# A change to a kernel

A Trainium2 kernel in Tile for eight cores. Each change is traced through the code before it is run; then its result is given, and at the end why.

## The inputs

From the reference program:

~~~python
D_MODEL = 1024
BATCH = 1
SEQ = 512
DEPTH = 1
LRU_WIDTH = 512
LRU_BLOCKS = 8
LRU_BLOCK_DIM = LRU_WIDTH // LRU_BLOCKS
LRU_CONV = 4
LRU_C = 8.0
N_HEADS = 8
HEAD_DIM = 64
ATT_WIDTH = N_HEADS * HEAD_DIM
MIX_WIDTH = LRU_WIDTH + ATT_WIDTH
IN_WIDTH = 2 * LRU_WIDTH + 3 * ATT_WIDTH
MOBA_BLOCK = 256
MOBA_TOPK = 3
Q_CHUNK = 32
D_FF = 3072
FFN_CONV = 3
PLE_DIM = 256
EPS = 1e-6
NEG = -1e30
kernel_name = "hymba_rglru_moba_convffn_ple"
_drawn_inputs = setup_float32
def setup_float32(seed: int = 0) -> dict:
    key = jax.random.key(0)
    ks = jax.random.split(key, 24)
    f32 = jnp.float32
    def nrm(k, shape, scale):
        return jax.random.normal(k, shape, f32) * scale
    def gain(k, shape):
        return 1.0 + 0.05 * jax.random.normal(k, shape, f32)
    u = jax.random.uniform(ks[9], (DEPTH, LRU_WIDTH), f32, 0.9, 0.999)
    a0 = u ** (1.0 / LRU_C)
    lru_lambda = jnp.log(a0) - jnp.log1p(-a0)
    return {
        "x": nrm(ks[0], (BATCH, SEQ, D_MODEL), 1.0),
        "p": nrm(ks[1], (DEPTH, BATCH, SEQ, PLE_DIM), 1.0),
        "ln_mix": gain(ks[2], (DEPTH, D_MODEL)),
        "w_in": nrm(ks[3], (DEPTH, D_MODEL, IN_WIDTH), D_MODEL ** -0.5),
        "conv_w": nrm(ks[4], (DEPTH, LRU_CONV, LRU_WIDTH), LRU_CONV ** -0.5),
        "conv_b": nrm(ks[5], (DEPTH, LRU_WIDTH), 0.01),
        "gate_a_w": nrm(ks[6], (DEPTH, LRU_BLOCKS, LRU_BLOCK_DIM, LRU_BLOCK_DIM), LRU_BLOCK_DIM ** -0.5),
        "gate_a_b": nrm(ks[7], (DEPTH, LRU_WIDTH), 0.01),
        "gate_x_w": nrm(ks[8], (DEPTH, LRU_BLOCKS, LRU_BLOCK_DIM, LRU_BLOCK_DIM), LRU_BLOCK_DIM ** -0.5),
        "gate_x_b": nrm(ks[10], (DEPTH, LRU_WIDTH), 0.01),
        "lru_lambda": lru_lambda,
        "q_gain": gain(ks[11], (DEPTH, HEAD_DIM)),
        "k_gain": gain(ks[12], (DEPTH, HEAD_DIM)),
        "w_out": nrm(ks[13], (DEPTH, MIX_WIDTH, D_MODEL), MIX_WIDTH ** -0.5),
        "ln_ffn": gain(ks[14], (DEPTH, D_MODEL)),
        "w_up": nrm(ks[15], (DEPTH, D_MODEL, 2 * D_FF), D_MODEL ** -0.5),
        "ffn_conv_w": nrm(ks[16], (DEPTH, FFN_CONV, D_FF), FFN_CONV ** -0.5),
        "ffn_conv_b": nrm(ks[17], (DEPTH, D_FF), 0.01),
        "w_down": nrm(ks[18], (DEPTH, D_FF, D_MODEL), D_FF ** -0.5),
        "ln_ple": gain(ks[19], (DEPTH, D_MODEL)),
        "w_ple_gate": nrm(ks[20], (DEPTH, D_MODEL, D_MODEL), D_MODEL ** -0.5),
        "w_ple_proj": nrm(ks[21], (DEPTH, PLE_DIM, D_MODEL), PLE_DIM ** -0.5),
    }
def setup_float32(seed=0):
    import zlib
    import numpy as np
    out = dict(_drawn_inputs(seed))
    spreads = {}
    factors = {'gate_a_b': 64.0,
     'gate_x_b': 60.922,
     'q_gain': 6.474,
     'k_gain': 7.162,
     'ffn_conv_b': 8.0,
     'ln_ple': 7.356,
     'conv_b': 2.798}
    for name, (base, spread) in spreads.items():
        noise = np.random.default_rng([zlib.crc32(name.encode()), seed]).standard_normal(out[name].shape)
        drawn = base * np.exp(spread * noise) if base else spread * noise
        out[name] = __import__('jax').numpy.asarray(drawn.astype(out[name].dtype))
    for name, factor in factors.items():
        out[name] = (out[name] * factor).astype(out[name].dtype)
    return out
def setup_inputs():
    return {k: jnp.asarray(v).astype(jnp.bfloat16) for k, v in setup_float32(0).items()}
~~~

## The kernel

This version passes the check below.

~~~python
import numpy as np
from concourse import mybir
import concourse.bass as bass
A = mybir.ActivationFunctionType
O = mybir.AluOpType
BF = mybir.dt.bfloat16
HF = mybir.dt.float16
F32 = mybir.dt.float32
AX = mybir.AxisListType
ET = mybir.EngineType
ALL = ("core_a", "core_b", "hbm")
GROUPS = [list(range(8))]
EPS = 1e-6
NEG = -1e30
def input_shard_spec():
    return {
        "p": (None, None, ALL, None),
        "conv_w": (None, None, ALL),
        "conv_b": (None, ALL),
        "gate_a_w": (None, ALL, None, None),
        "gate_a_b": (None, ALL),
        "gate_x_w": (None, ALL, None, None),
        "gate_x_b": (None, ALL),
        "lru_lambda": (None, ALL),
        "ffn_conv_w": (None, None, ALL),
        "ffn_conv_b": (None, ALL),
        "w_down": (None, ALL, None),
    }
def kernel(tc, ins, outs):
    nc = tc.nc
    pid = nc.sync.partition_id()
    with tc.sbuf_pool(name="sb", bufs=1) as sb, tc.psum_pool(name="ps", bufs=1) as pp:
        with tc.manual_schedule(engines={ET.PE, ET.Activation, ET.DVE, ET.Pool, ET.SP}):
            body(tc, ins, outs, sb, pp, pid)
def body(tc, ins, outs, sb, pp, pid):
    nc = tc.nc
    V, S, G, T, SP = nc.vector, nc.scalar, nc.gpsimd, nc.tensor, nc.sync
    out = outs[0]
    sync = mybir.DependencyInfo(mybir.DependencyClass.Sync, mybir.DependencyReason.SCHED_ONLY)
    def st(shape, dt, name, **kw):
        return sb.tile(shape, dt, name=name, **kw)
    def wk(name, dt=F32):
        return pp.tile([128, 512 if dt == F32 else 1024], dt, name=name, tag="wk", bufs=7)
    def after(ins_, dep):
        tc.add_manual_dep(ins_.ins, dep.ins.name, sync, reason="pace")
    x = ins["x"][0]
    xt = [st([128, 1024], BF, f"x{i}", tag=f"x{i}") for i in range(4)]
    wi = st([128, 8, 5, 64], BF, "wi")
    wsrc = ins["w_in"][0].rearrange("(k p) (g n) -> p k g n", p=128, g=5)
    def loadx(i):
        SP.dma_start(out=xt[i][:], in_=x[i * 128:(i + 1) * 128, :])
    def loadw(g):
        SP.dma_start(out=wi[:, :, g, :], in_=wsrc[:, :, g, bass.ds(pid * 64, 64)])
    loadx(0)
    loadx(1)
    loadx(2)
    loadw(2)
    loadw(3)
    loadx(3)
    loadw(0)
    loadw(1)
    loadw(4)
    grow = st([8, 128], BF, "grow")
    prow = st([28, 128], BF, "prow")
    pr = st([64, 140], BF, "pr")
    S.dma_start(out=grow[:], in_=ins["ln_mix"][0].rearrange("(k p) -> k p", p=128))
    S.preload_act_table_set("natural_log_exp_and_others")
    S.dma_start(out=pr[:, 131:132], in_=ins["lru_lambda"][0].unsqueeze(1))
    S.dma_start(out=pr[:, 134:138], in_=ins["conv_w"][0].rearrange("j c -> c j"))
    S.dma_start(out=pr[:, 132:133], in_=ins["q_gain"][0].unsqueeze(1))
    ident = st([128, 128], BF, "ident")
    G.memset(ident[:], 0.0)
    G.affine_select(out=ident[:], in_=ident[:], compare_op=O.not_equal, fill=1.0, base=0,
                    pattern=[[-1, 128]], channel_multiplier=1)
    G.dma_start(out=pr[:, 133:134], in_=ins["k_gain"][0].unsqueeze(1))
    G.dma_start(out=pr[:, 128:129], in_=ins["gate_a_b"][0].unsqueeze(1))
    G.dma_start(out=pr[:, 129:130], in_=ins["gate_x_b"][0].unsqueeze(1))
    G.dma_start(out=pr[:, 130:131], in_=ins["conv_b"][0].unsqueeze(1))
    G.dma_start(out=pr[:, 0:64], in_=ins["gate_a_w"][0, 0])
    G.dma_start(out=pr[:, 64:128], in_=ins["gate_x_w"][0, 0])
    zt = st([128, 512], BF, "zt")
    V.memset(zt[:], 0.0)
    mhalf = st([128, 1], F32, "mhalf")
    V.memset(mhalf[:], -0.5)
    blk = st([128, 128], BF, "blk")
    V.memset(blk[:], 0.0)
    V.memset(blk[0:64, 0:64], 1.0 / 64)
    V.memset(blk[64:128, 64:128], 1.0 / 64)
    onesd = st([128, 128], BF, "onesd")
    V.memset(onesd[:], 1.0 / 1024)
    onesb = st([128, 128], BF, "onesb")
    V.memset(onesb[:], 1.0)
    epst = st([128, 1], F32, "epst")
    V.memset(epst[:], EPS)
    tiny = st([128, 1], F32, "tiny")
    V.memset(tiny[:], 1e-18)
    lnhalf = st([128, 1], F32, "lnhalf")
    V.memset(lnhalf[:], float(np.log(0.5)))
    gwr = st([128, 128], BF, "gwr")
    gwi = st([128, 128], BF, "gwi")
    V.memset(gwr[:], 0.0)
    V.memset(gwi[:], 0.0)
    dz = st([64, 4, 192], BF, "dz")
    V.memset(dz[:], 0.0)
    xl = st([64, 515], HF, "xl")
    V.memset(xl[:, 0:3], 0.0)
    qa = st([65, 512], HF, "qa")
    ka = st([65, 512], HF, "ka")
    V.memset(qa[64:65, :], 1.0)
    identh = st([128, 128], HF, "identh")
    V.tensor_copy(identh[:], ident[:])
    ii2 = st([64, 128], BF, "ii2")
    V.tensor_copy(ii2[:, 0:64], ident[0:64, 0:64])
    V.tensor_copy(ii2[:, 64:128], ident[0:64, 0:64])
    sl = 2.0 ** -np.arange(1, 9, dtype=np.float64)
    tab = (sl[:, None] * (np.arange(512)[None, :] - 256)).astype(np.float16)
    tabd = nc.inline_tensor(tab, name="alibi")
    SP.dma_start(out=ka[64:65, :], in_=tabd[bass.ds(pid, 1), :])
    xo = st([64, 1024], BF, "xo")
    SP.dma_start(out=xo[:], in_=x[bass.ds(pid * 64, 64), :])
    po_ = st([64, 256], BF, "po_")
    SP.dma_start(out=po_[:], in_=ins["p"][0, 0])
    wo = st([128, 8, 1024], BF, "wo")
    wou = ins["w_out"][0].rearrange("(h r p) n -> h p r n", h=2, p=64)
    for r in (0, 1):
        for h in (0, 1):
            SP.dma_start(out=wo[64 * h:64 * h + 64, 4 * r:4 * r + 4, :], in_=wou[h, :, 4 * r:4 * r + 4, :])
    wu = st([128, 8, 2, 384], BF, "wu")
    wus = ins["w_up"][0].rearrange("(k p) (g n) -> p k g n", p=128, g=2)
    for g in (0, 1):
        SP.dma_start(out=wu[:, :, g, :], in_=wus[:, :, g, bass.ds(pid * 384, 384)])
    jt = pp.tile([128, 512], F32, name="jt", tag="jt", bufs=1)
    def warm(n):
        for _ in range(n):
            T.matmul(jt[:], zt[:, 0:128], zt[:], start=True, stop=True)
    ss = st([128, 4], F32, "ss")
    msx = st([128, 4], F32, "msx")
    rsx = st([128, 4], F32, "rsx")
    epx = st([128, 4], F32, "epx")
    dg = st([128, 4, 128], HF, "dg")
    dge = st([128, 4, 128], BF, "dge")
    uT = st([128, 8, 512], HF, "uT", tag="uT")
    junk = st([128, 1024], BF, "junk")
    plg, pqk, pv = wk("plg"), wk("pqk"), wk("pv")
    gmix = st([128, 8], F32, "gmix")
    def square(i):
        c = slice(i, i + 1)
        S.activation(junk[:], xt[i][:], A.Square, accum_out=ss[:, c])
        G.tensor_scalar(msx[:, c], ss[:, c], 1.0 / 1024, EPS, op0=O.mult, op1=O.add)
        G.tensor_tensor(rsx[:, c], msx[:, c], mhalf[:], op=O.pow)
        G.tensor_scalar(epx[:, c], msx[:, c], EPS, None, op0=O.mult)
    def diag(i):
        V.tensor_scalar(dg[:, i, :], ident[:], rsx[:, i:i + 1], None, op0=O.mult)
    def diage(i):
        V.tensor_scalar(dge[:, i, :], ident[:], epx[:, i:i + 1], None, op0=O.mult)
    def transp(i):
        tp = wk("tp", BF)
        for k in range(8):
            T.transpose(tp[:, k * 128:(k + 1) * 128], xt[i][:, k * 128:(k + 1) * 128], ident[:])
        V.tensor_tensor(uT[:, :, i * 128:(i + 1) * 128], tp[:].rearrange("p (k t) -> p k t", k=8),
                        gmix[:].unsqueeze(2).to_broadcast([128, 8, 128]), op=O.mult)
    def proj(dst, g, i):
        c = slice(i * 128, i * 128 + 128)
        for k in range(8):
            T.matmul(dst[:, c], wi[:, k, g:g + 2, :].rearrange("p g n -> p (g n)"), uT[:, k, c],
                     start=(k == 0), stop=(k == 7))
    warm(6)
    gp = wk("gp", BF)
    T.transpose(gp[:, 0:8], grow[:], ident[0:8, 0:8])
    V.tensor_copy(gmix[:], gp[:, 0:8])
    square(0)
    for j in range(4):
        G.tensor_scalar(dz[:, j, 64:128], ident[0:64, 0:64], pr[:, 134 + j:135 + j], None, op0=O.mult)
    for i in (1, 2, 3):
        square(i)
    transp(0)
    transp(1)
    diag(0)
    transp(2)
    diag(1)
    warm(1)
    proj(pqk, 2, 0)
    transp(3)
    diag(2)
    diag(3)
    for i in range(4):
        diage(i)
    proj(pqk, 2, 1)
    pd = wk("pd")
    T.matmul(pd[:, 0:138], ii2[:], pr[:, 0:138], start=True, stop=True)
    par = st([128, 10], F32, "par")
    S.copy(par[:], pd[:, 128:138])
    for h in (0, 64):
        S.copy(gwr[h:h + 64, h:h + 64], pd[h:h + 64, 0:64])
        S.copy(gwi[h:h + 64, h:h + 64], pd[h:h + 64, 64:128])
    t0 = st([128, 4], F32, "t0")
    S.activation(t0[:, 0:1], par[:, 3:4], A.Abs)
    S.activation(t0[:, 1:2], t0[:, 0:1], A.Exp, scale=-1.0)
    S.activation(t0[:, 2:3], t0[:, 1:2], A.Ln, bias=1.0)
    proj(pqk, 2, 2)
    for i in range(3):
        proj(plg, 0, i)
    rbp = wk("rbp")
    for i in range(4):
        T.matmul(rbp[:, i * 128:(i + 1) * 128], onesb[:], dg[:, i, :], start=True, stop=True)
    rb = st([128, 512], F32, "rb")
    S.copy(rb[:], rbp[:])
    proj(pqk, 2, 3)
    proj(plg, 0, 3)
    A1 = st([128, 1], F32, "A1")
    nA1 = st([128, 1], F32, "nA1")
    V.tensor_scalar(t0[:, 3:4], par[:, 3:4], -1.0, 0.0, op0=O.mult, op1=O.max)
    V.tensor_tensor(A1[:], t0[:, 2:3], t0[:, 3:4], op=O.add)
    V.tensor_scalar(nA1[:], A1[:], 4.0, None, op0=O.mult)
    V.tensor_scalar(A1[:], A1[:], -4.0, None, op0=O.mult)
    gb2 = st([128, 2], F32, "gb2")
    V.tensor_scalar(gb2[:], par[:, 0:2], 0.5, None, op0=O.mult)
    gq = st([128, 1], F32, "gq")
    V.tensor_scalar(gq[0:64], par[0:64, 4:5], 0.125, None, op0=O.mult)
    cmask = st([128, 128], BF, "cmask")
    G.memset(cmask[:], 0.0)
    G.affine_select(out=cmask[:], in_=cmask[:], compare_op=O.is_ge, fill=NEG, base=0,
                    pattern=[[-1, 128]], channel_multiplier=1)
    G.dma_start(out=prow[0:8], in_=ins["ln_ffn"][0].rearrange("(k p) -> k p", p=128))
    G.dma_start(out=prow[8:16], in_=ins["ln_ple"][0].rearrange("(k p) -> k p", p=128))
    G.dma_start(out=prow[16:25], in_=ins["ffn_conv_w"][0].rearrange("j (k p) -> (j k) p", p=128))
    G.dma_start(out=prow[25:28], in_=ins["ffn_conv_b"][0].rearrange("(k p) -> k p", p=128))
    y = st([128, 512], BF, "y")
    ya = st([128, 8, 64], BF, "ya")
    wd = st([128, 3, 1024], BF, "wd")
    wds = ins["w_down"][0].rearrange("(j p) n -> p j n", p=128)
    wg = st([128, 8, 1024], BF, "wg")
    wgs = ins["w_ple_gate"][0].rearrange("(k p) n -> p k n", p=128)
    wp = st([128, 2, 1024], BF, "wp")
    chunks = [(wp[:], ins["w_ple_proj"][0].rearrange("(k p) n -> p k n", p=128)), (wd[:], wds)]
    chunks += [(wg[:, 2 * h:2 * h + 2, :], wgs[:, 2 * h:2 * h + 2, :]) for h in range(4)]
    chunks = chunks[::-1]
    def load(n, dep=None):
        for _ in range(n):
            if chunks:
                o, i = chunks.pop()
                d = SP.dma_start(out=o, in_=i)
                if dep is not None:
                    after(d, dep)
    load(2)
    with tc.collective(replica_groups=GROUPS, shared_outs=[ya[:]], sems=1) as cc:
        (r1,) = cc.sems
        sq = st([128, 512], BF, "sq")
        S.square(sq[:], pqk[:])
        pms = wk("pms")
        for i in range(4):
            c = slice(i * 128, i * 128 + 128)
            T.matmul(pms[:, c], blk[:], sq[:, c], start=True, stop=False)
            T.matmul(pms[:, c], onesb[:], dge[:, i, :], start=False, stop=True)
        rq = st([128, 512], F32, "rq")
        S.activation(rq[:], pms[:], A.Ln)
        S.activation(rq[:], rq[:], A.Exp, scale=-0.5)
        S.preload_act_table_set("gelu_apprx_tanh_and_others")
        V.tensor_tensor(xl[:, 3:515], plg[0:64, :], rb[0:64, :], op=O.mult)
        pxc = wk("pxc")
        for j in range(4):
            for h in (0, 1):
                T.matmul(pxc[:, 0:256], dz[:, j, 64 - 64 * h:192 - 64 * h], xl[:, 256 * h + j:256 * h + j + 256],
                         start=(j == 0 and h == 0), stop=(j == 3 and h == 1))
        for i in range(4):
            c = slice(i * 128, i * 128 + 128)
            for k in range(8):
                T.matmul(pv[:, i * 64:(i + 1) * 64], uT[:, k, c], wi[:, k, 4, :], start=(k == 0), stop=(k == 7))
        gs = st([128, 256], F32, "gs")
        V.tensor_tensor(gs[0:64, :], plg[64:128, 0:256], rb[64:128, 0:256], op=O.mult)
        V.tensor_tensor(gs[64:128, :], plg[64:128, 256:512], rb[64:128, 256:512], op=O.mult)
        xc = st([128, 256], BF, "xc")
        V.tensor_scalar(xc[:], pxc[:, 0:256], par[:, 2:3], None, op0=O.add)
        V.scalar_tensor_tensor(qa[0:64, :], pqk[0:64, :], gq[0:64], rq[0:64, :], op0=O.mult, op1=O.mult)
        V.scalar_tensor_tensor(ka[0:64, :], pqk[64:128, :], par[64:128, 5:6], rq[64:128, :], op0=O.mult, op1=O.mult)
        pz = wk("pz")
        T.matmul(pz[:, 0:256], gwr[:], xc[:], start=True, stop=True)
        T.matmul(pz[:, 256:512], gwi[:], xc[:], start=True, stop=True)
        thr = st([128, 256], F32, "thr")
        thi = st([128, 256], F32, "thi")
        tn = st([128, 256], F32, "tn")
        gl = st([128, 256], F32, "gl")
        S.activation(thr[:], pz[:, 0:256], A.Tanh, bias=gb2[:, 0:1], scale=0.5)
        S.activation(thi[:], pz[:, 256:512], A.Tanh, bias=gb2[:, 1:2], scale=0.5)
        S.activation(tn[:], thr[:], A.Tanh, bias=nA1[:], scale=nA1[:])
        S.activation(gl[:], gs[:], A.Gelu_apprx_tanh)
        S.preload_act_table_set("natural_log_exp_and_others")
        warm(3)
        aa = st([128, 256], F32, "aa")
        S.activation(aa[:], thr[:], A.Exp, bias=A1[:], scale=A1[:])
        nm = st([128, 4], F32, "nm")
        sm = st([128, 4], F32, "sm")
        rc = st([128, 4], F32, "rc")
        sc, P, pt, PT = {}, {}, {}, {}
        def score(i):
            n = (i + 1) * 128
            sc[i] = wk("sc")
            T.matmul(sc[i][:, 0:n], qa[0:65, i * 128:(i + 1) * 128], ka[0:65, 0:n], start=True, stop=False)
            T.matmul(sc[i][:, n - 128:n], ident[:], cmask[:], start=False, stop=True)
        def rowmax(i):
            n = (i + 1) * 128
            V.tensor_reduce(nm[:, i:i + 1], sc[i][:, 0:n], axis=AX.X, op=O.max, negate=True)
        def expo(i):
            n = (i + 1) * 128
            P[i] = st([128, 512], HF, f"P{i}")
            S.activation(P[i][:, 0:n], sc[i][:, 0:n], A.Exp, bias=nm[:, i:i + 1], accum_out=sm[:, i:i + 1])
        def normp(i):
            n = (i + 1) * 128
            V.reciprocal(rc[:, i:i + 1], sm[:, i:i + 1])
            V.tensor_scalar(P[i][:, 0:n], P[i][:, 0:n], rc[:, i:i + 1], None, op0=O.mult)
            pt[i] = wk("pt", HF)
            for j in range(i + 1):
                T.transpose(pt[i][:, j * 128:(j + 1) * 128], P[i][:, j * 128:(j + 1) * 128], identh[:])
        def pvmul(i):
            n = (i + 1) * 128
            PT[i] = st([128, 512], HF, f"PT{i}")
            S.copy(PT[i][:, 0:n], pt[i][:, 0:n])
            for j in range(i + 1):
                T.matmul(po[0:64, i * 128:(i + 1) * 128], vv[:, j, :], PT[i][:, j * 128:(j + 1) * 128],
                         start=(j == 0), stop=(j == i))
        for i in (3, 2, 1, 0):
            score(i)
        warm(2)
        rowmax(3)
        expo(3)
        ix = st([128, 256], F32, "ix")
        vv = st([128, 4, 64], HF, "vv")
        V.scalar_tensor_tensor(ix[:], thi[:], 1.0, xc[:], op0=O.add, op1=O.mult)
        rowmax(2)
        rowmax(1)
        rowmax(0)
        V.tensor_tensor(vv[:], pv[:, 0:256].rearrange("p (i n) -> p i n", i=4),
                        rsx[:].unsqueeze(2).to_broadcast([128, 4, 64]), op=O.mult)
        po = wk("po")
        a2 = st([128, 256], F32, "a2")
        V.tensor_tensor(a2[:], aa[:], aa[:], op=O.mult)
        zz = st([128, 256], F32, "zz")
        V.scalar_tensor_tensor(zz[:], a2[:], 1.0, tn[:], op0=O.add, op1=O.mult)
        S.activation(zz[:], zz[:], A.Ln, bias=tiny[:])
        mu = st([128, 256], F32, "mu")
        S.activation(mu[:], zz[:], A.Exp, scale=0.5, bias=lnhalf[:])
        expo(2)
        expo(1)
        expo(0)
        hh = st([128, 256], F32, "hh")
        hl = st([128, 1], F32, "hl")
        normp(3)
        V.memset(mu[0:64, 0:1], 0.5)
        V.tensor_tensor(mu[:], mu[:], ix[:], op=O.mult)
        V.tensor_tensor_scan(hh[0:64, :], aa[0:64, :], mu[0:64, :], 0.0, op0=O.mult, op1=O.add)
        normp(2)
        pvmul(3)
        V.tensor_copy(hl[64:128], hh[0:64, 255:256])
        normp(1)
        pvmul(2)
        sc2 = V.tensor_tensor_scan(hh[64:128, :], aa[64:128, :], mu[64:128, :], hl[64:128], op0=O.mult, op1=O.add)
        normp(0)
        pvmul(1)
        pvmul(0)
        S.copy(y[64:128, :], po[0:64, :])
        V.tensor_tensor(y[0:64, 0:256], hh[0:64, :], gl[0:64, :], op=O.mult)
        V.tensor_tensor(y[0:64, 256:512], hh[64:128, :], gl[64:128, :], op=O.mult)
        n = cc.remote_dma_broadcast_einops(ya[:], y[:].rearrange("p (s f) -> p s f", s=8), remote_sem=r1,
                                           rearrange="R p S f -> S p R f")
        cc.wait_inc(r1, n, acquire=[ya[:]])
        e1 = cc.last_trigger
    ua = [st([128, 8, 256], BF, f"ua{h}") for h in (0, 1)]
    ra = st([128, 8, 64], F32, "ra")
    h1 = st([128, 8, 64], F32, "h1")
    xoT = st([128, 8, 64], BF, "xoT")
    pc = st([128, 28], F32, "pc")
    pcp = wk("pcp", BF)
    T.transpose(pcp[:, 0:28], prow[:], ident[0:28, 0:28])
    V.tensor_copy(pc[:], pcp[:, 0:28])
    gffn, gple = pc[:, 0:8], pc[:, 8:16]
    def fc(tap, j):
        return pc[:, 16 + 3 * tap + j:17 + 3 * tap + j]
    tpo = wk("tpo", BF)
    for k in range(8):
        T.transpose(tpo[:, k * 64:(k + 1) * 64], xo[:, k * 128:(k + 1) * 128], ident[0:64, 0:64])
    V.tensor_copy(xoT[:].rearrange("p k t -> p (k t)"), tpo[:, 0:512])
    ptp = wk("ptp", BF)
    for k in range(2):
        T.transpose(ptp[:, k * 64:(k + 1) * 64], po_[:, k * 128:(k + 1) * 128], ident[0:64, 0:64])
    pT = st([128, 2, 64], BF, "pT")
    V.tensor_copy(pT[:].rearrange("p k t -> p (k t)"), ptp[:, 0:128])
    warm(4)
    def gained(name, h, hsrc, gain):
        u = st([128, 4, 64], BF, f"{name}{h}")
        m = slice(4 * h, 4 * h + 4)
        V.tensor_tensor(u[:], hsrc[:, m, :], gain[:, m].unsqueeze(2).to_broadcast([128, 4, 64]), op=O.mult)
        return u
    sqh = st([128, 8, 64], BF, "sqh")
    def sumsq(h, hsrc, pm):
        for mm in range(4 * h, 4 * h + 4):
            T.matmul(pm[:, 0:64], onesd[:], sqh[:, mm, :], start=(mm == 0), stop=(mm == 7))
    def rstd(name, pm):
        rs = st([128, 64], F32, name)
        S.activation(rs[:], pm[:, 0:64], A.Ln, bias=epst[:])
        S.activation(rs[:], rs[:], A.Exp, scale=-0.5)
        return rs
    with tc.collective(replica_groups=GROUPS, shared_outs=[u[:] for u in ua] + [ra[:]], sems=3) as cc:
        ph = [wk("ph0"), wk("ph1")]
        pm = wk("pm")
        for h in (0, 1):
            m4 = slice(4 * h, 4 * h + 4)
            for m in range(4):
                for r in range(8):
                    T.matmul(ph[h][:, m * 64:(m + 1) * 64], wo[:, r, (4 * h + m) * 128:(4 * h + m + 1) * 128],
                             ya[:, r, :], start=(r == 0), stop=(r == 7))
            d = V.tensor_tensor(h1[:, m4, :], ph[h][:, 0:256].rearrange("p (m t) -> p m t", m=4), xoT[:, m4, :], op=O.add)
            u = gained("u2", h, h1, gffn)
            S.square(sqh[:, m4, :], h1[:, m4, :])
            n = cc.remote_dma_broadcast_einops(ua[h][:], u[:].rearrange("p k t -> p (k t)"), remote_sem=cc.sems[h],
                                               repeat="R p f -> S p R f")
        sumsq(0, h1, pm)
        sumsq(1, h1, pm)
        rs1 = rstd("rs1", pm)
        S.preload_act_table_set("gelu_apprx_tanh_and_others")
        cc.remote_dma_broadcast_einops(ra[:], rs1[:], remote_sem=cc.sems[2], repeat="R p f -> S p R f")
        for h in (0, 1):
            cc.wait_inc(cc.sems[h], n, acquire=[ua[h][:]])
        cc.wait_inc(cc.sems[2], n, acquire=[ra[:]])
    uav = [u[:].rearrange("p r (k t) -> p r k t", k=4) for u in ua]
    load(4, cc.last_trigger)
    warm(4)
    ppp = wk("ppp")
    for m in range(8):
        for k in range(2):
            T.matmul(ppp[:, m * 64:(m + 1) * 64], wp[:, k, m * 128:(m + 1) * 128], pT[:, k, :],
                     start=(k == 0), stop=(k == 1))
    ppj = st([128, 512], F32, "ppj")
    V.tensor_copy(ppj[:], ppp[:])
    warm(6)
    act = [st([128, 512], BF, f"act{j}") for j in range(3)]
    rt = [st([128, 8, 128], BF, f"rt{q}") for q in range(4)]
    dp = [st([128, 8, 2, 64], BF, f"dp{q}") for q in range(4)]
    def up(dst, g, j, hs):
        for h in hs:
            for k in range(4):
                T.matmul(dst[:], wu[:, 4 * h + k, g, j * 128:(j + 1) * 128], uav[h][:, :, k, :],
                         start=(h == 0 and k == 0), stop=(h == 1 and k == 3))
    with tc.collective(replica_groups=GROUPS, shared_outs=[a[:] for a in rt], sems=4) as cc:
        pg, pvv, ge = {}, {}, {}
        raf = ra[:].rearrange("p r t -> p (r t)")
        def conv(j):
            gr = st([128, 512], F32, "gr", tag=f"x{j % 2}")
            V.tensor_tensor(gr[:], pg[j][:], raf, op=O.mult)
            gc = st([128, 512], F32, "gc", tag=f"x{2 + j % 2}")
            S.activation(gc[:], gr[:], A.Identity, bias=fc(3, j), scale=fc(2, j))
            V.scalar_tensor_tensor(gc[:, 1:512], gr[:, 0:511], fc(1, j), gc[:, 1:512], op0=O.mult, op1=O.add)
            V.scalar_tensor_tensor(gc[:, 2:512], gr[:, 0:510], fc(0, j), gc[:, 2:512], op0=O.mult, op1=O.add)
            d = S.activation(gc[:], gc[:], A.Gelu_apprx_tanh)
            ge[j] = st([128, 512], F32, f"ge{j}")
            G.tensor_tensor(ge[j][:], gc[:], raf, op=O.mult)
            return d
        def glu(j):
            V.tensor_tensor(act[j][:], pvv[j][:], ge[j][:], op=O.mult)
        pdn = {}
        def down(m, js):
            if m not in pdn:
                pdn[m] = wk("pdn")
            for j in js:
                T.matmul(pdn[m][:], wd[:, j, m * 128:(m + 1) * 128], act[j][:], start=(j == 0), stop=(j == 2))
        def flush(m):
            o, i = dp[m // 2][:, :, m % 2, :], pdn[m][:].rearrange("p (s t) -> p s t", s=8)
            if m % 2 == 0:
                S.copy(o, i)
            else:
                V.tensor_copy(o, i)
                q = m // 2
                n = cc.remote_dma_broadcast_einops(rt[q][:], dp[q][:].rearrange("p s m t -> p s (m t)"),
                                                   remote_sem=cc.sems[q], rearrange="R p S f -> S p R f")
                cc.wait_inc(cc.sems[q], n, acquire=[rt[q][:]])
        pg[0], pvv[0] = wk("pg"), wk("pvv")
        for h in (0, 1):
            up(pg[0], 0, 0, (h,))
            up(pvv[0], 1, 0, (h,))
        conv(0)
        pg[1] = wk("pg")
        up(pg[1], 0, 1, (0, 1))
        glu(0)
        conv(1)
        pg[2] = wk("pg")
        up(pg[2], 0, 2, (0, 1))
        pvv[1] = wk("pvv")
        up(pvv[1], 1, 1, (0, 1))
        glu(1)
        conv(2)
        S.preload_act_table_set("natural_log_exp_and_others")
        pvv[2] = wk("pvv")
        up(pvv[2], 1, 2, (0, 1))
        for m in range(4):
            down(m, (0, 1))
        glu(2)
        for m in range(4):
            down(m, (2,))
            flush(m)
        for m in range(4, 8):
            down(m, (0, 1, 2))
            flush(m)
    om = [st([64, 512], BF, f"om{h}") for h in (0, 1)]
    oa = [st([64, 8, 512], BF, "oa0", tag="uT"), st([64, 8, 512], BF, "oa1")]
    h2 = st([128, 8, 64], F32, "h2")
    with tc.collective(replica_groups=GROUPS, shared_outs=[o[:] for o in oa], sems=2) as cc:
        gt = st([128, 512], F32, "gt")
        ob = st([128, 512], BF, "ob")
        pgt = [wk("pgt"), wk("pgt")]
        us = []
        def gate(ms, ks):
            for m in ms:
                for k in ks:
                    T.matmul(pgt[m // 4][:, (m % 4) * 64:(m % 4 + 1) * 64], wg[:, k, m * 128:(m + 1) * 128],
                             us[k // 4][:, k % 4, :], start=(m % 4 == 0 and k == 0), stop=(m % 4 == 3 and k == 7))
        def resid2(h):
            m = slice(4 * h, 4 * h + 4)
            V.tensor_tensor(h2[:, m, :], ph2[h][:, 0:256].rearrange("p (m t) -> p m t", m=4), h1[:, m, :], op=O.add)
            us.append(gained("u3", h, h2, gple))
            S.square(sqh[:, m, :], h2[:, m, :])
        ph2 = [wk("ph20"), wk("ph21")]
        def collect(q):
            for r in range(8):
                T.matmul(ph2[q // 2][:, 128 * (q % 2):128 * (q % 2) + 128], ident[:], rt[q][:, r, :],
                         start=(r == 0 and q % 2 == 0), stop=(r == 7 and q % 2 == 1))
        collect(0)
        collect(1)
        resid2(0)
        gate(range(8), range(0, 4))
        collect(2)
        collect(3)
        resid2(1)
        pm = wk("pm3")
        sumsq(0, h2, pm)
        sumsq(1, h2, pm)
        rs2 = rstd("rs2", pm)
        S.preload_act_table_set("sigmoid_and_others")
        gate(range(4), range(4, 8))
        gate(range(4, 8), range(4, 8))
        for h in (0, 1):
            c = slice(256 * h, 256 * h + 256)
            V.tensor_tensor(gt[:, c].rearrange("p (m t) -> p m t", m=4), pgt[h][:, 0:256].rearrange("p (m t) -> p m t", m=4),
                            rs2[:].unsqueeze(1).to_broadcast([128, 4, 64]), op=O.mult)
            S.activation(gt[:, c], gt[:, c], A.Sigmoid)
        pot = {}
        for h in (0, 1):
            c = slice(256 * h, 256 * h + 256)
            V.tensor_tensor(gt[:, c], gt[:, c], ppj[:, c], op=O.mult)
            V.tensor_tensor(ob[:, c], gt[:, c], h2[:, 4 * h:4 * h + 4, :].rearrange("p k t -> p (k t)"), op=O.add)
            pot[h] = wk("pot", BF)
            for k in range(4):
                T.transpose(pot[h][0:64, k * 128:(k + 1) * 128], ob[:, 256 * h + k * 64:256 * h + (k + 1) * 64], ident[:])
            S.copy(om[h][:], pot[h][0:64, 0:512])
            n = cc.remote_dma_broadcast_einops(oa[h][:], om[h][:], remote_sem=cc.sems[h], repeat="R p f -> S p R f")
        for h in (0, 1):
            cc.wait_inc(cc.sems[h], n, acquire=[oa[h][:]])
        dst = out[0].rearrange("(r t) f -> t r f", t=64)
        for h in (0, 1):
            SP.dma_start(out=dst[:, :, 512 * h:512 * h + 512], in_=oa[h][:])
~~~

## The check

Each version is built for the chip and then run in the instruction-level simulator with its race detector on. The run must end, and the outputs must be finite and agree with the reference within bounds. A version can fail by a data race, a semaphore race, a deadlock, NaN or inf, wrong values, a read of memory that it has not written, or a refusal by the build. The simulator fills memory that was never written with NaN and refuses most reads of bytes that still belong to an earlier tile. Tile gives a tile its slot at its first write; tiles of one tag take their slots in the order in which the code first writes them, while other ready work may be reordered; a deadlock over slots is found when the kernel is built.

## Change 1, to the kernel above

~~~diff
--- before.py
+++ after.py
@@ -95,7 +95,7 @@
     tiny = st([128, 1], F32, "tiny")
     V.memset(tiny[:], 1e-18)
     lnhalf = st([128, 1], F32, "lnhalf")
-    V.memset(lnhalf[:], float(np.log(0.5)))
+    V.memset(lnhalf[:], float(0.5 * np.log(0.5)))
     gwr = st([128, 128], BF, "gwr")
     gwi = st([128, 128], BF, "gwi")
     V.memset(gwr[:], 0.0)
@@ -181,11 +181,11 @@
     warm(1)
     proj(pqk, 2, 0)
     transp(3)
+    proj(pqk, 2, 1)
     diag(2)
     diag(3)
     for i in range(4):
         diage(i)
-    proj(pqk, 2, 1)
     pd = wk("pd")
     T.matmul(pd[:, 0:138], ii2[:], pr[:, 0:138], start=True, stop=True)
     par = st([128, 10], F32, "par")
@@ -198,14 +198,22 @@
     S.activation(t0[:, 1:2], t0[:, 0:1], A.Exp, scale=-1.0)
     S.activation(t0[:, 2:3], t0[:, 1:2], A.Ln, bias=1.0)
     proj(pqk, 2, 2)
-    for i in range(3):
-        proj(plg, 0, i)
+    proj(plg, 0, 0)
+    proj(pqk, 2, 3)
+    proj(plg, 0, 1)
+    sq = st([128, 512], BF, "sq")
+    S.square(sq[:], pqk[:])
     rbp = wk("rbp")
     for i in range(4):
         T.matmul(rbp[:, i * 128:(i + 1) * 128], onesb[:], dg[:, i, :], start=True, stop=True)
     rb = st([128, 512], F32, "rb")
     S.copy(rb[:], rbp[:])
-    proj(pqk, 2, 3)
+    pms = wk("pms")
+    for i in range(4):
+        c = slice(i * 128, i * 128 + 128)
+        T.matmul(pms[:, c], blk[:], sq[:, c], start=True, stop=False)
+        T.matmul(pms[:, c], onesb[:], dge[:, i, :], start=False, stop=True)
+    proj(plg, 0, 2)
     proj(plg, 0, 3)
     A1 = st([128, 1], F32, "A1")
     nA1 = st([128, 1], F32, "nA1")
@@ -245,13 +253,6 @@
     load(2)
     with tc.collective(replica_groups=GROUPS, shared_outs=[ya[:]], sems=1) as cc:
         (r1,) = cc.sems
-        sq = st([128, 512], BF, "sq")
-        S.square(sq[:], pqk[:])
-        pms = wk("pms")
-        for i in range(4):
-            c = slice(i * 128, i * 128 + 128)
-            T.matmul(pms[:, c], blk[:], sq[:, c], start=True, stop=False)
-            T.matmul(pms[:, c], onesb[:], dge[:, i, :], start=False, stop=True)
         rq = st([128, 512], F32, "rq")
         S.activation(rq[:], pms[:], A.Ln)
         S.activation(rq[:], rq[:], A.Exp, scale=-0.5)
@@ -286,8 +287,12 @@
         S.activation(gl[:], gs[:], A.Gelu_apprx_tanh)
         S.preload_act_table_set("natural_log_exp_and_others")
         warm(3)
+        lt = st([128, 2, 256], F32, "lt")
+        S.activation(lt[:, 0, :], tn[:], A.Ln, bias=tiny[:])
+        S.activation(lt[:, 1, :], tn[:], A.Ln, bias=1.0)
+        zz = st([128, 256], F32, "zz")
+        mu = st([128, 256], F32, "mu")
         aa = st([128, 256], F32, "aa")
-        S.activation(aa[:], thr[:], A.Exp, bias=A1[:], scale=A1[:])
         nm = st([128, 4], F32, "nm")
         sm = st([128, 4], F32, "sm")
         rc = st([128, 4], F32, "rc")
@@ -322,44 +327,41 @@
             score(i)
         warm(2)
         rowmax(3)
-        expo(3)
         ix = st([128, 256], F32, "ix")
         vv = st([128, 4, 64], HF, "vv")
         V.scalar_tensor_tensor(ix[:], thi[:], 1.0, xc[:], op0=O.add, op1=O.mult)
         rowmax(2)
+        V.tensor_tensor(zz[:], lt[:, 0, :], lt[:, 1, :], op=O.subtract)
+        expo(3)
+        S.activation(mu[:], zz[:], A.Exp, scale=0.5, bias=lnhalf[:])
+        S.activation(aa[:], thr[:], A.Exp, bias=A1[:], scale=A1[:])
         rowmax(1)
         rowmax(0)
         V.tensor_tensor(vv[:], pv[:, 0:256].rearrange("p (i n) -> p i n", i=4),
                         rsx[:].unsqueeze(2).to_broadcast([128, 4, 64]), op=O.mult)
         po = wk("po")
-        a2 = st([128, 256], F32, "a2")
-        V.tensor_tensor(a2[:], aa[:], aa[:], op=O.mult)
-        zz = st([128, 256], F32, "zz")
-        V.scalar_tensor_tensor(zz[:], a2[:], 1.0, tn[:], op0=O.add, op1=O.mult)
-        S.activation(zz[:], zz[:], A.Ln, bias=tiny[:])
-        mu = st([128, 256], F32, "mu")
-        S.activation(mu[:], zz[:], A.Exp, scale=0.5, bias=lnhalf[:])
         expo(2)
         expo(1)
         expo(0)
         hh = st([128, 256], F32, "hh")
         hl = st([128, 1], F32, "hl")
+        V.tensor_tensor(mu[:], mu[:], ix[:], op=O.mult)
+        V.tensor_scalar(mu[0:64, 0:1], ix[0:64, 0:1], 0.5, None, op0=O.mult)
         normp(3)
-        V.memset(mu[0:64, 0:1], 0.5)
-        V.tensor_tensor(mu[:], mu[:], ix[:], op=O.mult)
+        warm(7)
         V.tensor_tensor_scan(hh[0:64, :], aa[0:64, :], mu[0:64, :], 0.0, op0=O.mult, op1=O.add)
         normp(2)
+        V.tensor_copy(hl[64:128], hh[0:64, 255:256])
         pvmul(3)
-        V.tensor_copy(hl[64:128], hh[0:64, 255:256])
+        V.tensor_tensor_scan(hh[64:128, :], aa[64:128, :], mu[64:128, :], hl[64:128], op0=O.mult, op1=O.add)
         normp(1)
         pvmul(2)
-        sc2 = V.tensor_tensor_scan(hh[64:128, :], aa[64:128, :], mu[64:128, :], hl[64:128], op0=O.mult, op1=O.add)
         normp(0)
+        V.tensor_tensor(y[0:64, 0:256], hh[0:64, :], gl[0:64, :], op=O.mult)
         pvmul(1)
+        V.tensor_tensor(y[0:64, 256:512], hh[64:128, :], gl[64:128, :], op=O.mult)
         pvmul(0)
         S.copy(y[64:128, :], po[0:64, :])
-        V.tensor_tensor(y[0:64, 0:256], hh[0:64, :], gl[0:64, :], op=O.mult)
-        V.tensor_tensor(y[0:64, 256:512], hh[64:128, :], gl[64:128, :], op=O.mult)
         n = cc.remote_dma_broadcast_einops(ya[:], y[:].rearrange("p (s f) -> p s f", s=8), remote_sem=r1,
                                            rearrange="R p S f -> S p R f")
         cc.wait_inc(r1, n, acquire=[ya[:]])
@@ -447,13 +449,15 @@
             gr = st([128, 512], F32, "gr", tag=f"x{j % 2}")
             V.tensor_tensor(gr[:], pg[j][:], raf, op=O.mult)
             gc = st([128, 512], F32, "gc", tag=f"x{2 + j % 2}")
-            S.activation(gc[:], gr[:], A.Identity, bias=fc(3, j), scale=fc(2, j))
+            V.tensor_scalar(gc[:], gr[:], fc(2, j), fc(3, j), op0=O.mult, op1=O.add)
             V.scalar_tensor_tensor(gc[:, 1:512], gr[:, 0:511], fc(1, j), gc[:, 1:512], op0=O.mult, op1=O.add)
             V.scalar_tensor_tensor(gc[:, 2:512], gr[:, 0:510], fc(0, j), gc[:, 2:512], op0=O.mult, op1=O.add)
-            d = S.activation(gc[:], gc[:], A.Gelu_apprx_tanh)
+            S.activation(gc[:], gc[:], A.Gelu_apprx_tanh)
             ge[j] = st([128, 512], F32, f"ge{j}")
-            G.tensor_tensor(ge[j][:], gc[:], raf, op=O.mult)
-            return d
+            (V if j == 2 else G).tensor_tensor(ge[j][:], gc[:], raf, op=O.mult)
+        def gainw(ks):
+            for k in ks:
+                S.activation(wg[:, k, :], wg[:, k, :], A.Copy, scale=gple[:, k:k + 1])
         def glu(j):
             V.tensor_tensor(act[j][:], pvv[j][:], ge[j][:], op=O.mult)
         pdn = {}
@@ -476,18 +480,22 @@
         for h in (0, 1):
             up(pg[0], 0, 0, (h,))
             up(pvv[0], 1, 0, (h,))
+        gainw((0, 1))
         conv(0)
+        gainw((2, 3))
         pg[1] = wk("pg")
         up(pg[1], 0, 1, (0, 1))
-        glu(0)
         conv(1)
+        gainw((4, 5))
         pg[2] = wk("pg")
         up(pg[2], 0, 2, (0, 1))
+        glu(0)
         pvv[1] = wk("pvv")
         up(pvv[1], 1, 1, (0, 1))
+        conv(2)
+        gainw((6, 7))
+        S.preload_act_table_set("natural_log_exp_and_others")
         glu(1)
-        conv(2)
-        S.preload_act_table_set("natural_log_exp_and_others")
         pvv[2] = wk("pvv")
         up(pvv[2], 1, 2, (0, 1))
         for m in range(4):
@@ -514,9 +522,12 @@
                              us[k // 4][:, k % 4, :], start=(m % 4 == 0 and k == 0), stop=(m % 4 == 3 and k == 7))
         def resid2(h):
             m = slice(4 * h, 4 * h + 4)
-            V.tensor_tensor(h2[:, m, :], ph2[h][:, 0:256].rearrange("p (m t) -> p m t", m=4), h1[:, m, :], op=O.add)
-            us.append(gained("u3", h, h2, gple))
-            S.square(sqh[:, m, :], h2[:, m, :])
+            u = st([128, 4, 64], BF, f"u3{h}")
+            p2 = ph2[h][:, 0:256].rearrange("p (m t) -> p m t", m=4)
+            V.tensor_tensor(u[:], p2, h1[:, m, :], op=O.add)
+            us.append(u)
+            S.square(sqh[:, m, :], u[:])
+            V.tensor_tensor(h2[:, m, :], p2, h1[:, m, :], op=O.add)
         ph2 = [wk("ph20"), wk("ph21")]
         def collect(q):
             for r in range(8):
~~~

### Trace

1. The diff, hunk by hunk.
   - `lnhalf` becomes 0.5·ln 0.5.
   - `proj(pqk, 2, 1)` moves ahead of the diagonals.
   - `proj(pqk, 2, 3)`, `sq` and `pms` move up among the `plg` projections; their block leaves the first collective. Tag `wk` is touched.
   - New `lt` [128, 2, 256] F32 takes two Ln results; `zz` becomes their difference; `a2` goes; `aa`, `expo(3)` and `mu` move.
   - `mu[0:64, 0:1]` is now written after the multiply; `warm(7)` is added; scans and `y` writes are reordered.
   - In `conv`, DVE replaces ACT for the first tap, and `ge[2]` moves to DVE.
   - `gainw` scales `wg` in place on ACT; `glu(0)`, `conv(2)` and `glu(1)` are reordered.
   - `resid2` writes an ungained `u` and squares that.

2. Does the new `lnhalf` fit the new formula? With z = `nA1`·(1+`thr`), `aa` = e^-z and `tn` = tanh z. The old line formed (1+a²)·tn = 1−a², then 0.5·sqrt of it. Now tn/(1+tn) = (1−a²)/2, and `lt[:, 0, :]` − `lt[:, 1, :]` is its log. Half of that is 0.5·ln(1−a²) − 0.5·ln 2. The target is 0.5·ln(1−a²) − ln 2, so the bias must be −0.5·ln 2, which is `0.5 * np.log(0.5)`. `lnhalf` has no other reader.

3. Can Ln meet zero or a negative number? `lt[:, 0, :]` uses `bias=tiny[:]`, 1e-18, and `tn` is the tanh of a non-negative argument because `thr` ≥ −1. The second Ln takes 1+tn, between 1 and 2. Both run after `S.preload_act_table_set("natural_log_exp_and_others")`; the Trainium skill on ScalarE says that set holds exp and ln. The values are finite.

4. The first scan element: before, `mu` was set to 0.5 and then multiplied by `ix`. Now the multiply runs first and `V.tensor_scalar(mu[0:64, 0:1], ix[0:64, 0:1], 0.5, ...)` overwrites it with 0.5·ix. Both are on DVE, overlap in bytes and are tracked; the scan reads afterwards. The value is the same.

5. The early projections. PE now runs pqk0, tp3, pqk1, pd, pqk2, plg0, pqk3, plg1, rbp, pms, plg2, plg3. `uT` chunk 3 comes from `transp(3)`, written before pqk3 is issued. `S.square(sq[:], pqk[:])` needs columns 0:512, all four chunks now complete in code order. `dge` is written by `diage` on DVE, before `pms`, from `epx` on Pool. Do interleaved groups harm each other? `plg` and `pqk` are separate banks, and within a bank each 128-column group closes before the next `start`. Clearing bits leaves finished data alone. The same holds for each pair of matmuls in `pms`.

6. Slots, seven of them. First writes: gp, tp0, tp1, tp2, pqk, tp3, pd fill seven. plg takes gp's (read by `gmix`), rbp tp0's, pms tp1's, pxc tp2's, pv tp3's, pz pd's. sc3 can take rbp's after `S.copy(rb[:], rbp[:])`, sc2 pms's after the Ln, sc1 and sc0 two of plg, pqk, pxc, whose readers `gs`, `qa`/`ka`, `xc` precede on DVE. This order is the old one, so moving `pms` added no live tile. Does ACT wait on PE and PE on ACT? Square waits on pqk3; PE reaches rbp and stands at pms for `sq`; ACT then needs nothing later than rbp. No cycle.

7. The attention middle. DVE: rowmax3, ix, rowmax2, zz, rowmax1, rowmax0, vv, mu·ix, fix, normp(3). ACT: tn, gl, lt, lt, expo(3), mu, aa, expo(2), expo(1), expo(0), then the PT copies. zz needs only lt; expo(3) needs rowmax3; mu needs zz; mu·ix needs mu; normp(3) needs expo(3). Each edge points backwards in both lists. The later part: scan one, normp(2), `hl`, scan two, normp(1), normp(0), y; ACT copies PT3 after pt3. `aa` is written before either scan. The `warm(7)` matmuls write only `jt`, which nobody reads. The halves of `y` are partitions 0:64 by DVE and 64:128 by ACT, both before the broadcast.

8. `lt` adds 2 KiB and `a2` frees 1 KiB; the tiles sum to roughly 180 KB, well below the usable space, so it fits.

9. `conv`: `V.tensor_scalar(gc[:], gr[:], fc(2, j), fc(3, j), op0=O.mult, op1=O.add)` has two F32 pointer scalars, columns 22+j and 25+j of `pc`; the Trainium skill on VectorE requires one shared dtype, which holds. The formula equals Identity with scale and bias. Tags for j=0, 1, 2: gr in x0, x1, x0; gc in x2, x3, x2. For j=2, gc waits for the Pool read of gc0, which waits on gelu0 only. DVE `ge[2]` waits on gelu2, whose inputs are earlier DVE taps; `glu(1)` follows it. No loop.

10. PSUM there: pg0, pvv0, pg1, pg2, pvv1, pvv2 are six, pdn0 the seventh. pdn1 to pdn3 need releases: pg0, pg1 and pg2 go at the `gr` multiplies, pvv0 at `glu(0)`, pvv1 at `glu(1)`, all before `glu(2)` on DVE. `glu(1)` waits on pvv1, PE work before pvv2, so nothing stands behind itself.

11. `gainw`: who fills `wg` first? `load(2)` pops `wp` and `wd`; `load(4, cc.last_trigger)` pops the four `wg` chunks, k = 0..7. ACT's in-place scale at k in (0, 1) then waits for its DMA, which waits for the second collective's trigger, made before; nothing in that chain needs later ACT work. The calls cover (0,1), (2,3), (4,5), (6,7), each k once. The operand is bf16 SBUF with a [128,1] F32 scale; the ScalarE page allows pointer scale, and Copy is in every set. Does a Copy with pointer scale get refused? The Trainium skill says only that Copy gets its own operand handling, not a refusal.

12. Is the gain right and applied once? `wg` row k·128+p pairs with `gple[p, k]`, the same index `u` had. `resid2` no longer multiplies by `gple`, and `gate` reads `us[k // 4][:, k % 4, :]` in order. Square still takes the ungained residual, now bf16-rounded, a small change. `p2` is the sole PSUM input of each DVE add, and the second add holds the bank until h2 is done.

13. Weighing. No race, cycle or unwritten read appeared; the algebra of `mu` and of the gate agrees. The riskiest new access is the in-place scaling of `wg`, closed by `load(4, cc.last_trigger)` ahead of it and `gate` after it. The expectation is a pass, with a small residue on the operand form and rounding.

Verdict before the run: it passes the check (chance of passing: 88 in 100).

### Result

The version passed the check.

## Why change 1 passed

A near version read memory that it had not written, or went out of bounds:

~~~text
concourse.bass_interp.WorkerFailure: Worker process crashed during simulation: 1 (exit code 1), 2 (exit code 1), 3 (exit code 1), 4 (exit code 1), 5 (exit code 1), 6 (exit code 1), 7 (exit code 1), 8 (exit code 1)
Worker 1 raised RuntimeError: Attempt to read data for sbuf tensor zz_469 (id: 66) accessed memory that's uninitialized
(The other workers' errors are in this exception's `raised`, and on stderr.)
~~~

From that version to this one:

~~~diff
--- before.py
+++ after.py
@@ -328,11 +328,12 @@
         warm(2)
         rowmax(3)
-        expo(3)
-        S.activation(mu[:], zz[:], A.Exp, scale=0.5, bias=lnhalf[:])
-        S.activation(aa[:], thr[:], A.Exp, bias=A1[:], scale=A1[:])
         ix = st([128, 256], F32, "ix")
         vv = st([128, 4, 64], HF, "vv")
         V.scalar_tensor_tensor(ix[:], thi[:], 1.0, xc[:], op0=O.add, op1=O.mult)
         rowmax(2)
+        V.tensor_tensor(zz[:], lt[:, 0, :], lt[:, 1, :], op=O.subtract)
+        expo(3)
+        S.activation(mu[:], zz[:], A.Exp, scale=0.5, bias=lnhalf[:])
+        S.activation(aa[:], thr[:], A.Exp, bias=A1[:], scale=A1[:])
         rowmax(1)
         rowmax(0)
@@ -340,5 +341,4 @@
                         rsx[:].unsqueeze(2).to_broadcast([128, 4, 64]), op=O.mult)
         po = wk("po")
-        V.tensor_tensor(zz[:], lt[:, 0, :], lt[:, 1, :], op=O.subtract)
         expo(2)
         expo(1)
~~~

The place that could most easily have broken is the new chain into `mu`. `zz` is no longer built from `a2`. It is first written by `V.tensor_tensor(zz[:], lt[:, 0, :], lt[:, 1, :], op=O.subtract)` on DVE and read by `S.activation(mu[:], zz[:], A.Exp, scale=0.5, bias=lnhalf[:])` on ACT.

In this version the subtract stands in the code ahead of that activation, so the read has a writer to wait for. It comes after both Ln writes of `lt`. The subtract itself reads only `lt`; `rowmax(3)`, `ix` and `rowmax(2)` stand ahead of it on DVE, and none of them waits on ACT work after the Ln writes. ACT needs `nm` from `rowmax(3)` for `expo(3)`, then `zz`, and neither depends on later ACT work.

The near version had the same instructions, but the `mu` activation came before the subtract, which stood after `po = wk("po")`. Tile draws dependencies from accesses traced so far, so the read had no earlier write of `zz` to depend on. The message names exactly that tensor: `sbuf tensor zz_469` "accessed memory that's uninitialized".

The deciding rule, that never-written memory may as a rule not be read, comes from the check and the message. The values hold as well: tn/(1+tn) equals (1−a²)/2, so the bias must be half of ln 0.5, which the new `lnhalf` memset gives.

On a chip. No chip run of this version is shown, and a pass in the simulator leaves that open.

The trace in hindsight. The forecast was right. Step 7 decided it, with "zz needs only lt" and "mu needs zz" both pointing backwards in the printed order, though step 13 named the in-place scaling of `wg` as the riskiest access instead of `zz`. Step 6's slots recount, with gp, three tp, pqk, the fourth tp and pd filling seven. Step 5's order and step 10's six slots plus the first pdn also recount. The pass settles step 11's doubt on the Copy with a pointer scale for the build and simulator, and step 12's rounding doubt for the check's bounds. Step 8's total of roughly 180 KB was not shown as a sum; the build accepted the space.

To carry over. When a change replaces a tile's formula and moves its reader earlier, find the tile's first write under the new formula and check that the code prints it before every read, since a read traced first has no writer to wait for.
